# A change to a kernel

A Trainium2 kernel in raw Bass. Each change is traced through the code before it is run; then its result is given, and at the end why.

## The inputs

From the reference program:

~~~python
D_MODEL = 1024
BATCH = 1
SEQ = 128
DEPTH = 2
DEC_BATCH = 1
DEC_SEQ = 128
PAST_LEN = 128
F32 = jnp.float32
GRID_W = 64
HEAD_DIM = 64
HEADS_PER_GROUP = D_MODEL // (4 * HEAD_DIM)
MIX_WIDTH = 4 * HEADS_PER_GROUP * HEAD_DIM
WIN_HEADS = HEADS_PER_GROUP
WIN_KV_HEADS = WIN_HEADS // 2
WINDOW = 128
BLOCK = 128
DIFF_HEADS = HEADS_PER_GROUP
DIFF_HALF = HEAD_DIM // 2
MLA_HEADS = HEADS_PER_GROUP
MLA_Q_RANK = 3 * D_MODEL // 16
MLA_KV_RANK = D_MODEL // 8
MLA_NOPE = HEAD_DIM
MLA_ROPE = HEAD_DIM // 2
MLA_VDIM = HEAD_DIM
NA_HEADS = HEADS_PER_GROUP
NA_ROWS = 8
NA_COLS = 16
D_FF = ((8 * D_MODEL // 3 + 127) // 128) * 128
N_EXPERTS = 8
TOP_K = 2
D_FF_EXPERT = 7 * D_MODEL // 2
ROPE_THETA = 10000.0
EPS = 1e-6
NEG_INF = -1e30
DENSE_KEY_LIMIT = 2048
Q_BLOCK = 128
IN_WIDTH = sum(IN_SIZES)
kernel_name = 'hybrid_diffusion_parallel_heads_step'
~~~

The reference program's inputs, by name, type and shape:

~~~text
x_prompt: float32 [1, 128, 1024]
x_sample: float32 [1, 128, 1024]
cache_win_k: float32 [1, 2, 2, 128, 64]
cache_win_v: float32 [1, 2, 2, 128, 64]
cache_diff_k: float32 [1, 2, 4, 128, 64]
cache_diff_v: float32 [1, 2, 4, 128, 64]
cache_mla_ckv: float32 [1, 2, 128, 128]
cache_mla_kpe: float32 [1, 2, 128, 32]
cache_na_k: float32 [1, 2, 4, 128, 64]
cache_na_v: float32 [1, 2, 4, 128, 64]
c: float32 [1, 1024]
c_ctx: float32 [1024]
w_ada: float32 [2, 1024, 6144]
b_ada: float32 [2, 6144]
norm_mix_pre: float32 [2, 1024]
norm_mix_post: float32 [2, 1024]
norm_ffn_pre: float32 [2, 1024]
norm_ffn_post: float32 [2, 1024]
w_in: float32 [2, 1024, 2400]
w_o: float32 [2, 1024, 1024]
win_sink: float32 [2, 4]
diff_lq1: float32 [2, 32]
diff_lk1: float32 [2, 32]
diff_lq2: float32 [2, 32]
diff_lk2: float32 [2, 32]
diff_subln: float32 [2, 64]
mla_q_norm: float32 [2, 192]
mla_kv_norm: float32 [2, 128]
mla_wuq: float32 [2, 192, 384]
mla_wukv: float32 [2, 128, 512]
na_rpb: float32 [2, 4, 15, 31]
ffn_w_gate: float32 [1, 1024, 2816]
ffn_w_up: float32 [1, 1024, 2816]
ffn_w_down: float32 [1, 2816, 1024]
moe_router: float32 [1, 1024, 8]
moe_w_gate: float32 [1, 8, 1024, 3584]
moe_w_up: float32 [1, 8, 1024, 3584]
moe_w_down: float32 [1, 8, 3584, 1024]
~~~

## The kernel

This version passes the check below. Parts that the changes do not touch are left out, as marked.

~~~python
import math
from contextlib import ExitStack
import numpy as np
import concourse.bass as bass
from concourse import mybir
F32 = mybir.dt.float32
F32R = mybir.dt.float32r
I32 = mybir.dt.int32
ALU = mybir.AluOpType
ACT = mybir.ActivationFunctionType
AX = mybir.AxisListType.X
P = 128
D = 1024
KT = D // P
# ... lines 15 to 17 left out
HD = 64
# ... lines 19 to 33 left out
QA, KA, VA, QB, KB, VB, CQ, CKV, KPE, QD, KD, VD = 0, 256, 384, 512, 768, 1024, 1280, 1472, 1600, 1632, 1888, 2144
# ... lines 35 to 38 left out
KEYS = {"A": 0, "B0": 1, "B1": 2, "D": 3, "C": 5, "rope": 7}
QZ = {"A": 0, "B0": 1, "B1": 2, "D": 3, "C": 4, "rope": 5}
O_COL = {"A": 0, "B0": 256, "B1": 384, "C": 512, "D": 768}
K_WK, K_DK, K_NK, K_CKV, K_KPE, K_N = 0, 128, 384, 640, 768, 800
V_W, V_D, V_N, V_ALL = 0, 128, 384, 640
R_SINK, R_LAM, R_SUB, R_QN, R_KVN, R_N = 0, 4, 132, 196, 388, 516
ITEMS = ["A", "B0", "B1", "D", "C"]
FIRST = [["A", "B0", "B1", "D", "K", "C1"], ["A", "B0", "B1", "D", "Dc", "K", "BM", "C1"]]
LATER = ["C2", "C3", "C4", "C5"]
PREP = [FIRST[0] + LATER, FIRST[1] + LATER]
PREP_BANK = [{"A": 0, "B0": 2, "B1": 4, "D": 0, "K": 2, "C1": 4},
             {"A": 1, "B0": 3, "B1": 5, "D": 1, "Dc": 3, "K": 5, "BM": 1, "C1": 3}]
SCALE = {"A": HD ** -0.5, "B0": 32 ** -0.5, "B1": 32 ** -0.5, "D": HD ** -0.5, "C": 96 ** -0.5}
def constants():
# ... lines 53 to 63 left out
    for width, cc, sc in ((64, C_COS64, C_SIN64), (32, C_COS32, C_SIN32)):
        h = width // 2
        inv = np.float32(10000.0) ** (-np.arange(0, h, 2, dtype=np.float32) / np.float32(h))
        for half, pos in ((0, i // GRID_W), (1, i % GRID_W)):
# ... lines 68 to 70 left out
            c[:, sc + o:sc + o + h] = np.concatenate([-np.sin(ang), np.sin(ang)], 1)
# ... lines 72 to 135 left out
def program(nc, ins, outs):
# ... lines 137 to 140 left out
    with ExitStack() as ctx:
# ... lines 142 to 153 left out
        y_hi, y_lo = region_r("y_hi", 5120, [P, D]), region_r("y_lo", 9216, [P, D])
        back = region_r("back", 8704, [P, 2, P])
        cst = sb("cst", [P, C_N])
        x = sb("x", [P, 2, D])
        xn = sb("xn", [P, 2, D])
        x_hi_at = nc.sbuf_base
        x_hi = sb("x_hi", [P, 2, D], F32R)
        probs = nc.alloc_sbuf_tensor_at("probs", [P, 2, 4, 256], F32, offset=x_hi_at)
        x_lo = sb("x_lo", [P, 2, D], F32R)
# ... lines 163 to 170 left out
        small = sb("small", [P, 256])
        otmp = sb("otmp", [P, 256])
        sm = sb("sm", [P, 2, 32])
        lam = sb("lam", [P, 8])
        qz_at = nc.sbuf_base
        qz = sb("qz", [P, 6, 2, 4, P])
# ... lines 177 to 185 left out
        keys = [region[:, o1 + 1024 * s:o1 + 1024 + 2048 * s] for s in range(2)]
        o2 = o1 + 3072
        v_mla = [region[:, o2 + 256 * s:o2 + 256 + 512 * s] for s in range(2)]
        bm = region[:, o2 + 768:o2 + 1280]
# ... lines 190 to 195 left out
        pt_sb = [proj[1][:, QB:QB + 512], proj[1][:, QD:QD + 512]]
        ct = [xn[:, s, 512:1024] for s in range(2)]
        hT = [region[:, D * s:D * (s + 1)] for s in range(2)]
        hrow = [region[:, 2048 + D * s:2048 + D * (s + 1)] for s in range(2)]
        sil = region[:, 4096:4608]
        hid = region[:, 4608:5120]
        acc = [region[:, 6144 + D * s:6144 + D * (s + 1)] for s in range(2)]
# ... lines 203 to 205 left out
        hTn = [region[:, o1 + D * s:o1 + D * (s + 1)] for s in range(2)]
        rt = region[:, 8960:9152].rearrange("p (a b) -> p a b", a=12)
        rtr = region[:, 9152:9216].rearrange("p (k e) -> p k e", k=KT)
        kp4 = [xn[:, 0, 384:512], xn[:, 1, 0:128], xn[:, 1, 128:256]]
# ... lines 210 to 214 left out
        ps = ctx.enter_context(nc.psum_tensor("ps", [P, 8, 512], F32))
# ... lines 216 to 239 left out
        scores, sm_bias, probs_ready, pT, pt_evac, o_mm, o_evac = (sem(n) for n in ("scores", "softmax_bias", "probs_ready", "probs_T", "probs_T_evac", "o_mm", "o_evac"))
# ... lines 241 to 247 left out
        m_sil, m_h, m_T, m_hi, m_lo = (sem(n) for n in ("moe_silu", "moe_h", "moe_hT", "moe_h_hi", "moe_h_lo"))
        m_y0, m_y1, m_c, m_acc = (sem(n) for n in ("moe_y_half0", "moe_y_half1", "moe_comb", "moe_acc"))
        out_ctx = [sem("out_ctx0"), sem("out_ctx1")]
        out_x = sem("out_x")
        pool_step, act_step, dve_step = sem("pool_step"), sem("act_step"), sem("dve_step")
        NOUT = 8 * 16
        N_LAYER = (6 + 2 + 6 + 8 + 4) * 16
        def row_ps(m):
            return ps[:, row_bank(m), :]
        def col_ps(l, k):
            return ps[:, COL_BANK.get((l, k), 1), 0:16]
        def np_(s):
            return len(PREP[s])
        def nk_of(s):
            return P * (1 + s)
        def prep_copies(s, step, b):
            nk, k = nk_of(s), keys[s]
            def halves(i, src):
                return [(qz[64 * g:64 * g + 64, i, s, g:4:2, :],
                         ps[64 * g:64 * g + 64, b, src:src + 256].rearrange("p (r q) -> p r q", r=2)) for g in range(2)]
            def quarters(i):
                return [(qz[32 * j:32 * j + 32, i, s, j, :], ps[32 * j:32 * j + 32, b, 0:P]) for j in range(4)]
            def blocks(n, count=1):
                return k[:, KEYS[n] * nk:(KEYS[n] + count) * nk]
            def pairs(n, src, nks):
                return (blocks(n, 2).rearrange("p (r k) -> p r k", r=2)[:, :, nks:nks + src.shape[2]], src)
            if step == "A":
                return halves(QZ["A"], 0) + [(blocks("A"), ps[:, b, 256:256 + nk])]
            if step in ("B0", "B1"):
                return quarters(QZ[step]) + [(blocks(step), ps[:, b, P:P + nk])]
            if step == "D":
                return halves(QZ["D"], 0) + [pairs("D", ps[:, b, 256:512].rearrange("p (r k) -> p r k", r=2), 0)]
            if step == "Dc":
                return [pairs("D", ps[:, b, 0:256].rearrange("p (r k) -> p r k", r=2), P)]
            if step == "C1":
                return [(ct[s][0:96, 0:256], ps[0:96, b, 0:256]), (ct[s][:, 256:256 + nk], ps[:, b, 256:256 + nk])]
# ... lines 284 to 290 stand in the diff
                return [(v_mla[s][:, 0:2 * nk], ps[:, b, 0:2 * nk])]
            return quarters(QZ["rope"])
        def prep_bank(s, k):
            return PREP_BANK[s][PREP[s][k]] if k < len(FIRST[s]) else 6
        def out_view(s):
            return ps[:, 3, 256 * s:256 * s + 256]
        def T_bank(l, which, s):
            return 4 * s if l or which else 2 * s
        def o_T(s):
            return ps[:, 6:8, :] if s == 0 else ps[:, 4:6, :]
        def proj_copies(s, j):
            src = ps[:, 2 + 2 * (j % 2) + s, :]
            o = WIN_N * j
            if j:
                return [(proj[s][:, o:o + WIN_N], src[:, 0:WIN_N])]
            return [(proj[s][:, 0:256].rearrange("p (r g d) -> p r g d", r=2, g=2),
                     src[:, 0:256].rearrange("p (g r d) -> p r g d", r=2, g=2)),
                    (proj[s][:, 256:WIN_N], src[:, 256:WIN_N])]
        def score_view(s):
# ... lines 310 to 315 stand in the diff
            return w_hi[:, slot(c), n] if slot(c) < 2 else w_hi3[:, n]
        def split_lo(c, n):
            return w_lo[:, slot(c), n] if slot(c) < 2 else w_lo3[:, n]
        block = ctx.enter_context(nc.Block())
        @block.sync
        def _(sp):
            def slot_free(r):
                if r < NRAW:
                    return
                before = STREAM[r - NRAW] if r - NRAW < MOE_R else None
                if before is None:
                    sp.wait_ge(lo_done, r - NRAW - MOE_R + MOE_U + 1)
                elif before[0] == "ada":
                    sp.wait_ge(ada_used, ada_end(*before[1:]))
                else:
                    sp.wait_ge(lo_done, SPLIT.index(before) + 1)
            def fetch(slot, dst, src):
                sp.dma_start(dst, src).then_inc(raw_in[slot], 16)
            def rows4(r, src, rows0, cols, col0):
                slot_free(r)
                fetch(r % NRAW, raw[:, r % NRAW, 0:4 * cols].rearrange("p (k n) -> p k n", k=4),
                      src[rows0:rows0 + 512, col0:col0 + cols].rearrange("(k p) n -> p k n", p=P))
            def ffn_gu(slot, w, f):
                fetch(slot, raw[:, slot, :].rearrange("p (k n) -> p k n", k=KT),
                      w[0, :, bass.ds(256 * f, 256)].rearrange("(k p) n -> p k n", p=P))
            def ffn_d(slot, f):
                fetch(slot, raw[:, slot, :].rearrange("p (t n) -> p t n", t=2),
                      fwd[0, bass.ds(256 * f, 256), :].rearrange("(t p) n -> p t n", p=P))
            def load(r):
                what, l, n = STREAM[r]
                if what == "ada":
                    rows4(r, w_ada[l], 512 * (n % 2), 512, 512 * (n // 2))
                elif what == "win":
                    rows4(r, w_in[l], 512 * (n % 2), WIN_N, WIN_N * (n // 2))
                elif what == "wo":
                    rows4(r, w_o[l], 512 * (n % 2), 512, 512 * (n // 2))
# ... lines 352 to 434 left out
        def _(pool):
# ... lines 436 to 448 left out
            def rstd(dst, ssq, eps, done):
                n = ssq.shape[-1]
                link(pool.tensor_scalar(ssq, ssq, eps, None, ALU.add))
                pool.tensor_tensor(dst, ssq, cst[:, C_NEGH:C_NEGH + 1].to_broadcast([P, n]), ALU.pow).then_inc(done, 1)
            def norm_rstd(l, which, s):
                q = 4 * l + 2 * which + s
                pool.wait_ge(nsq, q + 1)
                rstd(stat[:, 3 * q + 2:3 * q + 3], stat[:, 3 * q:3 * q + 1], D * EPS, nrs)
            def post_half(l, s):
                o = 24 + 3 * (4 * l + s)
                pool.wait_ge(psq, sq_count(l, 0, s, 0))
                link(pool.tensor_scalar(stat[:, 120 + o // 3:121 + o // 3], stat[:, o:o + 1], D * EPS, None, ALU.add))
            def post_rstd(l, which, s):
# ... lines 462 to 464 left out
                if which:
                    rstd(stat[:, o + 2:o + 3], stat[:, o:o + 1], D * EPS, prs)
                else:
                    rstd(stat[:, o + 2:o + 3], stat[:, o + 1:o + 2], stat[:, 120 + o // 3:121 + o // 3], prs)
            def layer_loads(l):
                q = in_layer[l]
                if l:
                    pool.wait_ge(o_evac, 10)
                else:
                    pool.wait_ge(hi_done, 2)
                for dst, src in ((kcache[:, K_WK:K_WK + 128], cwk), (kcache[:, K_DK:K_DK + 256], cdk),
                                 (kcache[:, K_NK:K_NK + 256], cnk), (vcache[:, V_W:V_W + 128], cwv),
                                 (vcache[:, V_D:V_D + 256], cdv), (vcache[:, V_N:V_N + 256], cnv)):
                    pool.dma_start(dst.rearrange("p (h d) -> p h d", d=HD),
# ... lines 479 to 481 left out
                for i in range(2):
                    src = wuq_d[l, 96 * i:96 * i + 96, :].rearrange("p (h d) -> p h d", h=4)
                    o = 384 * i
                    pool.dma_start(wuq[0:96, o:o + 256].rearrange("p (h d) -> p h d", h=4), src[:, :, 0:HD]).then_inc(q, 16)
                    pool.dma_start(wuq[0:96, o + 256:o + 384].rearrange("p (h d) -> p h d", h=4), src[:, :, HD:96]).then_inc(q, 16)
                src = wukv_d[l].rearrange("p (h d) -> p h d", h=4)
                pool.dma_start(wukv[:, 0:256].rearrange("p (h d) -> p h d", h=4), src[:, :, 0:HD]).then_inc(q, 16)
                pool.dma_start(wukv[:, 256:512].rearrange("p (h d) -> p h d", h=4), src[:, :, HD:P]).then_inc(q, 16)
# ... lines 490 to 492 left out
                for qr in range(2):
                    for kr in range(2):
                        first = (l * 4 * RPB_R + kr - qr + 7) * RPB_C - (GRID_W - 1) + NA_COLS - 1
                        pool.dma_start(bm[64 * qr:64 * qr + 64, :].rearrange("p (h k) -> p h k", h=4)[:, :, 64 * kr:64 * kr + 64],
                                       bass.AP(tensor=rpb.tensor, offset=first,
                                               ap=[[1, 64], [RPB_R * RPB_C, 4], [1, 64]])).then_inc(q, 16)
            def context_outputs(l):
                pool.wait_ge(win_evac[0], NWIN * (l + 1))
                for o, n, dst in ((KA, 2, nwk), (VA, 2, nwv), (KB, 4, ndk), (VB, 4, ndv), (KD, 4, nnk), (VD, 4, nnv)):
                    pool.dma_start(dst[0, l].rearrange("h t d -> t h d"),
                                   proj[0][:, o:o + n * HD].rearrange("p (h d) -> p h d", d=HD)).then_inc(out_ctx[l], 16)
# ... lines 504 to 506 left out
            for l in range(DEPTH):
                if l == 0:
                    pool.memset(qz[:, 4:6, :, :, :], 0.0)
# ... lines 510 to 513 left out
                pool.memset(qz[:, 0:4, :, :, :], 0.0).then_inc(qz_zero, 1)
                for s in range(2):
# ... lines 516 to 518 left out
                    link(pool.tensor_scalar(stat[:, o + 2:o + 3], stat[:, o:o + 1], 1.0 / QR, EPS, ALU.mult, ALU.add))
                    link(pool.tensor_scalar(stat[:, o + 3:o + 4], stat[:, o + 1:o + 2], 1.0 / P, EPS, ALU.mult, ALU.add))
                    pool.tensor_tensor(stat[:, o + 4:o + 6], stat[:, o + 2:o + 4],
                                       cst[:, C_NEGH:C_NEGH + 1].to_broadcast([P, 2]), ALU.pow).then_inc(crs, 1)
                context_outputs(l)
                for s in range(2):
# ... lines 525 to 527 left out
                    rstd(stat[:, o + 8:o + 12], stat[:, o:o + 4], HD * EPS, drs)
# ... lines 529 to 544 left out
        def _(act):
            split = [0]
            def hi(t, c):
# ... lines 548 to 552 left out
                act.activation(split_hi(c, slice(0, width(c))), raw[:, r % NRAW, 0:width(c)], ACT.Copy).then_inc(hi_done, 1)
# ... lines 554 to 564 left out
            def rows(l, k):
                m = SECTIONS.index((l, k))
                if m >= 2:
                    act.wait_ge(col_T, m - 1)
                act.wait_ge(ada_used, ada_end(l, 4 * k + 3))
                act.activation(mrow[:, m % 2, :], row_ps(m), ACT.Copy).then_inc(row_evac, 1)
            def norm_sq(l, which, s):
# ... lines 572 to 576 left out
                act.activation(xn[:, s, :], x[:, s, :], ACT.Square, accum_out=stat[:, 3 * q:3 * q + 1]).then_inc(nsq, 1)
            def norm_scale(l, which, s):
                q = 4 * l + 2 * which + s
                act.wait_ge(nrs, q + 1)
                for h in range(2):
                    act.activation(xn[:, s, 512 * h:512 * h + 512], x[:, s, 512 * h:512 * h + 512], ACT.Copy,
# ... lines 583 to 596 left out
            def exps(l, i):
                it, s = ITEMS[i // 2], i % 2
                act.wait_ge(sm_bias, 10 * l + i + 1)
                nk = nk_of(s)
                biased = it == "D" and s == 1
                for h in range(4):
                    src = probs[:, s, h, 0:nk] if biased else score_view(s)[:, h, :]
                    last = act.activation(probs[:, s, h, 0:nk], src, ACT.Exp, bias=sm[:, s, 4 + h:5 + h],
                                          scale=1.0 if biased else SCALE[it], accum_out=sm[:, s, 8 + h:9 + h])
                last.then_inc(probs_ready, 1)
                if it == "A":
                    act.wait_ge(sink_d, 2 * l + s + 1)
                    act.activation(sm[:, s, 16:20], sm[:, s, 12:16], ACT.Exp).then_inc(sink_e, 1)
# ... lines 610 to 631 left out
            def gate_rows(l, which, s, b):
                q = 4 * l + 2 * which + s
                act.wait_ge(gb, q + 1)
                act.activation(xn[:, s, :].rearrange("p (a b) -> p a b", a=2), ps[:, b:b + 2, :], ACT.Copy).then_inc(gbs, 1)
            def ffn():
# ... lines 637 to 657 left out
                for f in range(2 * FLOOP, NFF - 1):
                    block(0, FFN_U + 2 + 3 * f, f)
                    if f == 7:
                        rows(1, 1)
# ... lines 662 to 664 left out
                rows(1, 0)
# ... lines 666 to 730 left out
            for l in range(DEPTH):
                if l == 0:
# ... lines 733 to 736 left out
                    rows(0, 1)
                    rows(0, 0)
# ... lines 739 to 742 left out
                else:
# ... lines 744 to 751 left out
                    rows(1, 2)
# ... lines 753 to 760 left out
                def c_sq(s):
                    act.wait_ge(win_evac[s], NWIN * (l + 1))
                    o, r = 192 * s, 48 + 6 * (2 * l + s)
                    act.activation(xn[:, 0, o:o + QR], proj[s][:, CQ:CQ + QR], ACT.Square, accum_out=stat[:, r:r + 1])
# ... lines 765 to 767 left out
                act.activation(kp4[0].rearrange("p (h d) -> p h d", h=4),
                               proj[0][:, KPE:KPE + 32].unsqueeze(1).to_broadcast([P, 4, 32]), ACT.Copy).then_inc(kp4_ready[0], 1)
# ... lines 770 to 775 left out
                if l == 0:
                    rows(0, 2)
                for i in range(10):
                    if i in (4, 8):
                        rows(l, 2 + i // 4)
# ... lines 781 to 805 left out
                rows(l, 5)
# ... lines 807 to 821 left out
        def _(dve):
# ... lines 823 to 827 left out
            def lo(t, c):
# ... lines 829 to 831 left out
                n = slice(0, width(c))
# ... lines 833 to 837 left out
            def b2(v, n):
                return v.unsqueeze(2).to_broadcast([P, v.shape[1], n])
# ... lines 840 to 844 left out
            def init_columns():
                dve.wait_ge(init_T, 1)
                dve.tensor_scalar(gcol[:, :, :, :], ps[:, 4, 0:64].rearrange("p (a l k) -> p a l k", a=4, l=DEPTH), math.sqrt(D), None, ALU.mult)
# ... lines 848 to 850 left out
            def section(l, k):
# ... lines 852 to 855 left out
                if k % 3 == 0:
                    dve.tensor_tensor(mod[:, l, k, :, :], src, b2(bcol[:, l, k, :], 2), ALU.add).then_inc(mod_ready, 1)
                else:
                    link(dve.tensor_tensor(mtmp[:, :, :], src, b2(bcol[:, l, k, :], 2), ALU.add))
                    g = gcol[:, {1: 0, 2: 1, 4: 2, 5: 3}[k], l, :]
                    dve.scalar_tensor_tensor(out=mod[:, l, k, :, :], in0=mtmp[:, :, :], scalar=1.0 if k % 3 == 1 else 0.0,
                                             in1=b2(g, 2), op0=ALU.add, op1=ALU.mult).then_inc(mod_ready, 1)
                dve.wait_ge(mod_ready, sections[0])
            def norm_h(l, which, s):
                q = 4 * l + 2 * which + s
                h = h_of(l, which)[s]
                for k in range(KT):
                    if k % 4 == 0:
                        dve.wait_ge(nT, 2 * q + k // 4 + 1)
                    last = dve.tensor_scalar(h[:, P * k:P * k + P], ps[:, T_bank(l, which, s) + k // 4, P * (k % 4):P * (k % 4) + P],
                                             mod[:, l, 3 * which + 1, k, s:s + 1], mod[:, l, 3 * which, k, s:s + 1],
                                             ALU.mult, ALU.add)
                    if k % 4 == 3:
                        last.then_inc(nh, 1)
            def norm_lo(l, which, s):
                q = 4 * l + 2 * which + s
                for h in range(2):
                    n = slice(512 * h, 512 * h + 512)
                    dve.wait_ge(nhi, 2 * q + h + 1)
                    dve.tensor_sub(x_lo[:, s, n], h_of(l, which)[s][:, n], x_hi[:, s, n]).then_inc(nlo, 1)
            def rope(v, g, w):
                cc, sc = (C_COS64, C_SIN64) if w == 64 else (C_COS32, C_SIN32)
                n = g * w
                t1, t2 = xn[:, 1, 0:n], xn[:, 1, 512:512 + n]
                cos = cst[:, cc:cc + w].unsqueeze(1).to_broadcast([P, g, w])
                sin = cst[:, sc:sc + w].rearrange("p (a b m) -> p a b m", a=2, b=2)
                v4 = v.rearrange("p (g a b m) -> p g a b m", g=g, a=2, b=2)
                t4 = t2.rearrange("p (g a b m) -> p g a b m", g=g, a=2, b=2)
                for a in range(2):
                    for h in range(2):
                        dve.tensor_tensor(t4[:, :, a, h, :], v4[:, :, a, 1 - h, :],
                                          sin[:, a, h, :].unsqueeze(1).to_broadcast([P, g, w // 4]), ALU.mult)
                link(dve.tensor_tensor(t1.rearrange("p (g w) -> p g w", g=g), v.rearrange("p (g w) -> p g w", g=g), cos, ALU.mult))
                return dve.tensor_tensor(v, t1, t2, ALU.add)
            def prep(l, k):
                step, b = PREP[1][k], prep_bank(1, k)
                dve.wait_ge(prep_mm[1], np_(1) * l + k + 1)
                if k == 0:
                    dve.wait_ge(qz_zero, l + 1)
                if step == "BM":
                    mask = cst[:, C_MASK:C_MASK + P].unsqueeze(1).to_broadcast([P, 4, P])
                    dve.tensor_tensor(bm.rearrange("p (h k) -> p h k", h=4), ps[:, b, :].rearrange("p (h k) -> p h k", h=4),
                                      mask, ALU.add).then_inc(prep_evac[1], 1)
                    return
                for dst, src in prep_copies(1, step, b):
                    last = dve.tensor_copy(dst, src)
                last.then_inc(prep_evac[1], 1)
                if step == "C2":
                    dve.wait_ge(prep_evac[1], np_(1) * l + k + 1)
                    rope_small(small[:, P:2 * P]).then_inc(qr_ready, 1)
            def rope_small(v):
                t1, t2 = otmp[:, 0:P], otmp[:, P:2 * P]
                sin = cst[:, C_SIN32:C_SIN32 + 32].rearrange("p (a b m) -> p a b m", a=2, b=2)
                v4 = v.rearrange("p (g a b m) -> p g a b m", g=4, a=2, b=2)
                t4 = t2.rearrange("p (g a b m) -> p g a b m", g=4, a=2, b=2)
                for a in range(2):
                    for h in range(2):
                        dve.tensor_tensor(t4[:, :, a, h, :], v4[:, :, a, 1 - h, :],
                                          sin[:, a, h, :].unsqueeze(1).to_broadcast([P, 4, 8]), ALU.mult)
                link(dve.tensor_tensor(t1.rearrange("p (g w) -> p g w", g=4), v.rearrange("p (g w) -> p g w", g=4),
                                       cst[:, C_COS32:C_COS32 + 32].unsqueeze(1).to_broadcast([P, 4, 32]), ALU.mult))
                return dve.tensor_tensor(v, t1, t2, ALU.add)
            def soft_pre(l, i):
                it, s = ITEMS[i // 2], i % 2
                sc = SCALE[it]
                v = score_view(s)
                dve.wait_ge(scores, 10 * l + i + 1)
# ... lines 928 to 935 stand in the diff
                    return
                link(dve.tensor_reduce(mx, v, AX, ALU.max))
                if it != "A":
                    dve.tensor_scalar(nb, mx, -sc, None, ALU.mult).then_inc(sm_bias, 1)
                    return
                sink = par[:, R_SINK:R_SINK + 4]
                link(dve.scalar_tensor_tensor(out=sm[:, s, 24:28], in0=mx, scalar=sc, in1=sink, op0=ALU.mult, op1=ALU.max))
                dve.tensor_scalar(nb, sm[:, s, 24:28], -1.0, None, ALU.mult).then_inc(sm_bias, 1)
                dve.tensor_sub(sm[:, s, 12:16], sink, sm[:, s, 24:28]).then_inc(sink_d, 1)
            def soft_T(l, i):
                s = i % 2
                dve.wait_ge(pT, 10 * l + i + 1)
                for kb in range(1 + s):
                    last = dve.tensor_copy(pt_sb[kb], ps[:, kb, :])
                last.then_inc(pt_evac, 1)
                if ITEMS[i // 2] == "A":
                    dve.wait_ge(sink_e, 2 * l + s + 1)
                    link(dve.tensor_add(sm[:, s, 8:12], sm[:, s, 8:12], sm[:, s, 16:20]))
                link(dve.reciprocal(sm[:, s, 20:24], sm[:, s, 8:12]))
            def soft_out(l, i):
                it, s = ITEMS[i // 2], i % 2
                n = 10 * l + i + 1
                dve.wait_ge(o_mm, n)
# ... lines 959 to 966 stand in the diff
                dve.wait_ge(o_evac, n)
                ob = xn[:, s, O_COL[it]:O_COL[it] + P].rearrange("p (h d) -> p h d", h=2)
                link(dve.scalar_tensor_tensor(out=ob, in0=t[:, :, 1, :], scalar=lam[:, 4:5], in1=t[:, :, 0, :],
                                              op0=ALU.mult, op1=ALU.add))
                if it == "B1":
                    o4 = xn[:, s, 256:512]
                    link(dve.tensor_mul(otmp[:, :], o4, o4))
                    st = 72 + 12 * (2 * l + s)
                    dve.tensor_reduce(stat[:, st:st + 4], otmp[:, :].rearrange("p (h d) -> p h d", h=4), AX,
                                      ALU.add).then_inc(dsq, 1)
            def gated(l, which, s, j=None):
                q = 4 * l + 2 * which + s
                dve.wait_ge(psq, sq_count(l, which, s, j))
                dve.wait_ge(gbs, q + 1)
                g = xn[:, s, :].rearrange("p (a b) -> p a b", a=2)
                y = ps[:, 2 + 2 * s:4 + 2 * s, :] if q < 6 else acc[s].rearrange("p (a b) -> p a b", a=2)
                if j is None:
                    link(dve.tensor_mul(g, y, g))
                else:
                    link(dve.tensor_mul(g[:, j, :], y[:, j, :], g[:, j, :]))
            def residual(l, which, s):
                q = 4 * l + 2 * which + s
                dve.wait_ge(prs, q + 1)
                dve.scalar_tensor_tensor(out=x[:, s, :], in0=xn[:, s, :], scalar=stat[:, 26 + 3 * q:27 + 3 * q], in1=x[:, s, :],
                                         op0=ALU.mult, op1=ALU.add).then_inc(x_upd, 1)
            def ffn():
                def hidden(f):
                    dve.wait_ge(f_sil, f + 1)
                    dve.tensor_mul(hid.rearrange("p (s n) -> p s n", s=2), ps[:, 6:8, 256:512],
                                   sil.rearrange("p (s n) -> p s n", s=2)).then_inc(f_h, 1)
                def h_rest(f):
                    dve.wait_ge(f_hi, f + 1)
                    dve.tensor_sub(h_lo[:, :], ps[:, 0, :], h_hi[:, :]).then_inc(f_lo, 1)
                def block(t, c, f, begun=False, middle=None):
                    if not begun:
                        lo(t, c)
# ... lines 1003 to 1023 left out
            def route():
# ... lines 1025 to 1028 left out
                rev = cst[:, C_REV8:C_REV8 + 8].unsqueeze(1).to_broadcast([P, 2, NE])
                def first_max(sel, v, m):
                    link(dve.tensor_reduce(m, v, AX, ALU.max))
                    link(dve.tensor_tensor(eq, v, b2(m, NE), ALU.is_equal))
                    link(dve.tensor_tensor(eq, eq, rev, ALU.mult))
# ... lines 1034 to 1040 left out
                link(dve.scalar_tensor_tensor(out=rest, in0=sel1, scalar=-3.0e38, in1=logit, op0=ALU.mult, op1=ALU.add))
# ... lines 1042 to 1046 left out
                link(dve.tensor_scalar(tmp[:, 0, 0:2], ex, 1.0, None, ALU.add))
                link(dve.reciprocal(g1, tmp[:, 0, 0:2]))
                link(dve.tensor_mul(g2, ex, g1))
                link(dve.tensor_tensor(wt, sel1, b2(g1, NE), ALU.mult))
                link(dve.tensor_tensor(tmp, sel2, b2(g2, NE), ALU.mult))
# ... lines 1052 to 1055 left out
                for s in range(2):
                    link(dve.scalar_tensor_tensor(out=tmp[:, s, :], in0=ps[:, 6, 8 * s:8 * s + 8], scalar=1.0,
                                                  in1=mask[:, s, :], op0=ALU.add, op1=ALU.mult))
# ... lines 1059 to 1065 left out
            def picks(p, e):
                iota = cst[:, C_IOTA:C_IOTA + P]
                for s in range(2):
                    dve.tensor_scalar(pick[:, s, :], iota, pos[:, p, s, bass.ds(e, 1)], None, ALU.is_equal)
                    last = dve.tensor_scalar(pickw[:, s, :], iota, pos[:, p, s, bass.ds(e, 1)], comb[:, s, bass.ds(e, 1)],
                                             ALU.is_equal, ALU.mult)
# ... lines 1072 to 1076 left out
            def moe(p):
# ... lines 1078 to 1085 left out
                def y_rest(e):
                    dve.wait_ge(m_y0, e + (8 * p + 1))
                    dve.scalar_tensor_tensor(out=y_lo[:, :].rearrange("p (a b) -> p a b", a=2), in0=ps[:, 2:4, :], scalar=gate,
                                             in1=y_hi[:, :].rearrange("p (a b) -> p a b", a=2), op0=ALU.mult,
# ... lines 1090 to 1133 left out
            for l in range(DEPTH):
                lam_init = 0.8 - 0.6 * math.exp(-0.3 * l)
                if l == 0:
# ... lines 1137 to 1139 left out
                    for s in range(2):
                        dve.wait_ge(nT, 2 * s + 2)
                        last = dve.tensor_tensor(h[s], ps[:, 2 * s:2 * s + 2, :].rearrange("p a (b t) -> p (a b) t", t=P),
                                                 b2(mod[:, 0, 1, :, s], P), ALU.mult)
                    link(last)
                    section(0, 0)
                    for s in range(2):
                        for n in range(2):
                            dve.tensor_tensor(h[s][:, 4 * n:4 * n + 4, :], h[s][:, 4 * n:4 * n + 4, :],
                                              b2(mod[:, 0, 0, 4 * n:4 * n + 4, s], P), ALU.add).then_inc(nh, 1)
# ... lines 1150 to 1171 left out
                link(rope(proj[1][:, QA:QA + 384], 6, 64))
                link(rope(proj[1][:, QB:QB + 512], 16, 32))
                link(rope(proj[1][:, KPE:KPE + 32], 1, 32))
                dve.tensor_copy(kp4[1].rearrange("p (h d) -> p h d", h=4),
                                proj[1][:, KPE:KPE + 32].unsqueeze(1).to_broadcast([P, 4, 32])).then_inc(roped, 1)
                dve.tensor_copy(kp4[2].rearrange("p (h d) -> p h d", h=4),
                                kcache[:, K_KPE:K_KPE + 32].unsqueeze(1).to_broadcast([P, 4, 32])).then_inc(kp4_ready[1], 1)
                for s in range(2):
                    dve.wait_ge(crs, 2 * l + s + 1)
                    r = 48 + 6 * (2 * l + s)
                    for o, n, g, c in ((CQ, QR, R_QN, 4), (CKV, P, R_KVN, 5)):
                        v = proj[s][:, o:o + n]
                        last = dve.scalar_tensor_tensor(out=v, in0=v, scalar=stat[:, r + c:r + c + 1], in1=par[:, g:g + n],
                                                        op0=ALU.mult, op1=ALU.mult)
                    last.then_inc(cnorm, 1)
                dve.wait_ge(cnorm, 2 * l + 2)
                for i in range(2):
                    o = R_LAM + 64 * i
                    last = dve.tensor_tensor_reduce(out=xn[:, 1, 512 + 32 * i:544 + 32 * i], in0=par[:, o:o + 32], in1=par[:, o + 32:o + 64],
                                                    scale=1.0, scalar=0.0, op0=ALU.mult, op1=ALU.add, accum_out=lam[:, i:i + 1])
# ... lines 1192 to 1195 left out
                link(dve.scalar_tensor_tensor(out=lam[:, 4:5], in0=lam[:, 3:4], scalar=-lam_init, in1=lam[:, 2:3],
                                              op0=ALU.add, op1=ALU.subtract))
                link(dve.tensor_scalar(par[:, R_SUB:R_SUB + 64], par[:, R_SUB:R_SUB + 64], (1.0 - lam_init) * math.sqrt(HD), None, ALU.mult))
                soft_pre(l, 0)
                for i in range(10):
# ... lines 1201 to 1208 left out
                    if i in (6, 7):
# ... lines 1210 to 1212 left out
                        o4 = xn[:, s, 256:512].rearrange("p (h d) -> p h d", h=4)
                        st = 80 + 12 * n
                        link(dve.tensor_tensor(o4, o4, b2(stat[:, st:st + 4], HD), ALU.mult))
                        dve.tensor_tensor(o4, o4, par[:, R_SUB:R_SUB + 64].unsqueeze(1).to_broadcast([P, 4, HD]),
                                          ALU.mult).then_inc(o_ready, 1)
# ... lines 1218 to 1256 left out
        def _(pe):
# ... lines 1258 to 1312 left out
            def cols(k, n):
                return slice(n * k, n * k + n)
            def norm_T(l, which, s):
# ... lines 1316 to 1318 left out
                for k in range(KT):
                    if k % 4 == 0:
                        pe.wait_ge(nxn, 2 * q + k // 4 + 1)
                    last = pe.transpose(ps[:, T_bank(l, which, s) + k // 4, cols(k % 4, P)], xn[:, s, cols(k, P)], ident())
# ... lines 1323 to 1328 left out
            def gates(l, which, s, b):
# ... lines 1330 to 1334 left out
                for i in range(KT):
                    last = pe.matmul(ps[:, b + i // 4, cols(i % 4, P)], mod[:, l, k, i, s:s + 1].to_broadcast([P, P]), ident(),
# ... lines 1337 to 1339 left out
            def prep(l, s, k):
                step, b, nk = PREP[s][k], prep_bank(s, k), nk_of(s)
# ... lines 1342 to 1352 left out
                def T(c, src, n=P):
                    return pe.transpose(o[0:n, cols(c, P)], src, ident())
                if step == "A":
# ... lines 1356 to 1360 left out
                elif step in ("B0", "B1"):
# ... lines 1362 to 1366 left out
                elif step == "D":
# ... lines 1368 to 1377 left out
                    last = T(2, pj[:, CKV:CKV + P])
                    if s:
                        last = T(3, kcache[:, K_CKV:K_CKV + P])
                elif step == "C2":
                    pe.wait_ge(in_layer[l], N_LAYER)
                    for r in range(3):
                        for i in range(2):
                            cq = ct[s][0:96, cols(i, P)]
                            if r < 2:
                                last = pe.matmul(o[:, cols(r, P)], wuq[0:96, 384 * i + P * r:384 * i + P * r + P], cq, start=i == 0, stop=i == 1)
                            else:
                                last = pe.matmul(o[:, cols(2, P)], cq, wuq[0:96, 384 * i + 256:384 * i + 384], start=i == 0, stop=i == 1)
                elif step in ("C3", "C4"):
                    for r in range(2):
                        if step == "C3":
                            last = pe.matmul(o[:, 256 * r:256 * r + nk], wukv[:, cols(r, P)], ct[s][:, 256:256 + nk],
                                             start=True, stop=True)
                        elif r <= s:
                            last = pe.matmul(o[:, cols(r, 256)], ct[s][:, 256 + P * r:384 + P * r], wukv[:, 256:512],
                                             start=True, stop=True)
                elif step == "K":
                    pe.wait_ge(kp4_ready[s], l + 1)
                    last = T(0, kp4[s])
                    if s:
                        last = T(1, kp4[2])
                elif step == "C5":
                    if s:
                        pe.wait_ge(qr_ready, l + 1)
                    last = T(0, small[:, P * s:P * s + P])
                else:
                    last = pe.matmul(o, cst[:, C_ANTI:C_ANTI + P], bm, start=True, stop=True)
                last.then_inc(prep_mm[s], 1)
            def item_scores(l, i):
                it, s = ITEMS[i // 2], i % 2
                nk, v = nk_of(s), score_view(s)
                if i == 0:
                    for t in range(2):
# ... lines 1415 to 1427 stand in the diff
                pe.wait_ge(probs_ready, n + 1)
                if n:
                    pe.wait_ge(pt_evac, n)
                if i in (3, 5, 9):
                    pe.wait_ge(mod_ready, SECTIONS.index((l, {3: 2, 5: 3, 9: 4}[i])) + 1)
                for kb in range(1 + i % 2):
                    for h in range(4):
                        last = pe.transpose(ps[:, kb, cols(h, P)], probs[:, i % 2, h, cols(kb, P)], ident())
# ... lines 1436 to 1446 stand in the diff
                    elif it == "D":
                        vs = (proj[s][:, VD + HD * h:VD + HD * h + HD], vcache[:, V_N + HD * h:V_N + HD * h + HD])
                    elif it == "C":
                        vs = [v_mla[s][:, cols(4 * kb + h, HD)] for kb in range(1 + s)]
                    else:
# ... lines 1452 to 1458 stand in the diff
                def some(n):
                    if l == 0:
                        ada(0, n)
                some(8)
                for k in range(3):
                    prep(l, 0, k)
                some(9)
                for k in range(3, 5):
                    prep(l, 0, k)
                prep(l, 1, 0)
                prep(l, 1, 1)
                some(10)
                for k in range(2, 7):
                    prep(l, 1, k)
                prep(l, 0, 5)
                prep(l, 1, 7)
                some(11)
                item_scores(l, 0)
                for i in range(10):
                    if i + 1 < 10:
                        item_scores(l, i + 1)
                    item_T(l, i)
                    if i < 8:
                        prep(l, i % 2, len(FIRST[i % 2]) + i // 2)
                        ada(l, 12 + i)
                    if i in (2, 4, 8):
                        columns(l, {2: 2, 4: 3, 8: 4}[i])
                    item_out(l, i)
            def out_T(l, s):
                pe.wait_ge(o_ready, 2 * l + s + 1)
                pe.wait_ge(o_evac, 10 * l + 9 + s)
                pe.wait_ge(row_evac, SECTIONS.index((l, 4)) + 1)
                for k in range(KT):
                    last = pe.transpose(o_T(s)[:, k // 4, cols(k % 4, P)], xn[:, s, cols(k, P)], ident())
                last.then_inc(oT, 1)
            def out_projection(l):
                out_T(l, 0)
                for j in range(2):
                    for s in range(2):
# ... lines 1498 to 1500 left out
                        for h in range(2):
                            last = products_of(s, wo_u(l, j) + h, [(ps[:, 2 + 2 * s + j, :], *xcols(s, 4 * h + k), cols(k, 512),
# ... lines 1503 to 1513 left out
            def dense():
                def gate_up(t, c, up):
                    products(t, c, [(ps[:, 6 + s, 256 * up:256 * up + 256], *xcols(s, k), cols(k, 256), k == 0, k == KT - 1)
                                    for s in range(2) for k in range(KT)])
                def hidden_T(f):
                    pe.wait_ge(f_h, f + 1)
                    for s in range(2):
                        for r in range(2):
                            last = pe.transpose(ps[:, 0, cols(2 * s + r, P)], hid[:, 256 * s + P * r:256 * s + P * r + P], ident())
                    last.then_inc(f_T, 1)
                def down(t, c, f, first=False, final=False):
                    pe.wait_ge(f_hi, f + 1)
                    pe.wait_ge(f_lo, f + 1)
                    products(t, c, [(ps[:, 2 + 2 * s + n, :], h_hi[:, 256 * s + P * r:256 * s + P * r + P],
                                     h_lo[:, 256 * s + P * r:256 * s + P * r + P], slice(1024 * r + 512 * n, 1024 * r + 512 * n + 512),
# ... lines 1529 to 1538 left out
                for s in range(2):
                    if s:
                        pe.wait_ge(row_evac, SECTIONS.index((0, 5)) + 1)
                    for up in range(2):
                        products_of(s, FFN_U + up,
                                    [(ps[:, 6 + s, 256 * up:256 * up + 256], *xcols(s, k), cols(k, 256), k == 0, k == KT - 1)
# ... lines 1545 to 1573 left out
                for s in range(2):
                    last = products_of(s, c, [(ps[:, 2 + 2 * s + n, :], h_hi[:, 256 * s + P * r:256 * s + P * r + P],
                                               h_lo[:, 256 * s + P * r:256 * s + P * r + P],
                                               slice(1024 * r + 512 * n, 1024 * r + 512 * n + 512), False, r == 1)
# ... lines 1578 to 1580 left out
            def route():
                pe.wait_ge(in_rtr, 16)
                pe.wait_ge(nh, 16)
                for s in range(2):
                    for k in range(KT):
                        last = pe.matmul(ps[:, 4, cols(s, NE)], hT[s][:, cols(k, P)], rtr[:, k, :], start=k == 0, stop=k == KT - 1)
                last.then_inc(r_mm, 1)
                for s in range(2):
                    for k in range(KT):
                        last = pe.transpose(ps[:, 2 * s + k // 4, cols(k % 4, P)], hT[s][:, cols(k, P)], ident())
# ... lines 1591 to 1596 left out
                mask = [rt[:, 5, cols(s, NE)] for s in range(2)]
                for n, pair in enumerate(((up, None), (one, up), (one, one))):
                    for s, m in enumerate(pair):
                        if m is not None:
                            last = pe.matmul(ps[:, 6, cols(n, NE)], m, mask[s], start=s == 0, stop=s == 1 or pair[1] is None)
                last.then_inc(r_pos, 1)
            def moe(p):
                b = MOE_U + 42 * NE * p
                def gather(n):
                    pe.wait_ge(m_pick, n + (9 * p + 1))
                    for k in range(KT):
                        for s in range(2):
                            last = pe.matmul(ps[:, 4 + k // 4, cols(k % 4, P)], hrow[s][:, cols(k, P)], pick[:, s, :],
                                             start=s == 0, stop=s == 1)
                    last.then_inc(m_gath, 1)
                def gate_up(t, c, up):
                    for h in range(2):
                        products(t, c + h, [(ps[:, 6 + up, :], *xcols(0, 4 * h + k), cols(k, 512), h == 0 and k == 0, h == 1 and k == 3)
                                            for k in range(4)])
                def hidden_T(n):
                    pe.wait_ge(m_h, n + 2)
                    for r in range(4):
                        last = pe.transpose(ps[:, 0, cols(r, P)], hid[:, cols(r, P)], ident())
                    last.then_inc(m_T, 1)
                def down(t, c, n, first=False, final=False):
                    pe.wait_ge(m_hi, n + 1)
                    pe.wait_ge(m_lo, n + 1)
                    for h in range(2):
                        products(t, c + h, [(ps[:, 2 + q, :], h_hi[:, cols(2 * h + r, P)], h_lo[:, cols(2 * h + r, P)],
                                             slice(1024 * r + 512 * q, 1024 * r + 512 * q + 512),
                                             first and h == 0 and r == 0, final and h == 1 and r == 1)
                                            for r in range(2) for q in range(2)])
                def combine(e):
# ... lines 1630 to 1632 left out
                    for s in range(2):
                        for h in range(2):
                            pe.matmul(ps[:, 4 - 2 * s + h, :], back[:, s, :], y_hi[:, cols(h, 512)], start=True, stop=False)
                            last = pe.matmul(ps[:, 4 - 2 * s + h, :], back[:, s, :], y_lo[:, cols(h, 512)], start=False, stop=True)
                        last.then_inc(m_c, 1)
                def expert(e, first):
# ... lines 1639 to 1647 left out
                    for t in range(2):
                        pe.transpose(ps[:, 1, cols(t, P)], pick[:, t, :], ident())
# ... lines 1650 to 1679 left out
            for l in range(DEPTH):
# ... lines 1681 to 1699 left out
                for j in range(NWIN):
                    for s in range(2):
                        if j >= 2:
                            pe.wait_ge(win_evac[s], NWIN * l + j - 1)
                        for h in range(2):
                            if j == 0:
                                norm_ready(l, 0, s, h)
                            last = products_of(s, win_u(l, j) + h,
                                               [(ps[:, 2 + 2 * (j % 2) + s, 0:WIN_N], *xcols(s, 4 * h + k), cols(k, WIN_N),
# ... lines 1709 to 1733 left out
_OUTS = [(1, P, D), (1, P, D), (1, DEPTH, 2, P, HD), (1, DEPTH, 2, P, HD), (1, DEPTH, 4, P, HD), (1, DEPTH, 4, P, HD),
         (1, DEPTH, P, P), (1, DEPTH, P, 32), (1, DEPTH, 4, P, HD), (1, DEPTH, 4, P, HD)]
# ... lines 1736 to 1749 left out
~~~

## The check

Each version is built for the chip and then run in the instruction-level simulator with its race detector on. The run must end, and the outputs must be finite and agree with the reference within bounds. A version can fail by a data race, a semaphore race, a deadlock, NaN or inf, wrong values, a read of memory that it has not written, or a refusal by the build. The simulator fills memory that was never written with NaN and refuses most reads of bytes that still belong to an earlier tile. The race detector takes semaphore waits and drains, with what follows from them, as order. Queue order serves between TensorE's matmuls and transposes, except in the row-tile case below; on another engine it does not order a compute instruction's write after an earlier compute instruction's read, whatever the distance. It also counts as data races, when nothing orders them, two engines on one PSUM bank and 32-partition quadrant, reads included; two matmuls from different row tiles of one tiling mode into one bank and quadrant; and two Pool instructions in which different Q7 cores both read or both write the same 16 partitions, the cores being counted from each operand's start partition. A wait on an engine's compute instruction covers its earlier compute instructions. Most reads of SBUF or PSUM bytes last written under another tensor's name are refused, padding included.

## Change 1, to the kernel above

~~~diff
--- before.py
+++ after.py
@@ -284,7 +284,8 @@
             if step == "K":
                 return [(blocks("rope"), ps[:, b, 0:nk])]
             if step == "C2":
-                return [(small[:, P * s:P * s + P], ps[:, b, 256:384])] + halves(QZ["C"], 0)
+                return [(small[:, P * s:P * s + P].rearrange("p (a b d) -> p b a d", a=2, b=2),
+                         ps[:, b, 256:384].rearrange("p (b a d) -> p b a d", a=2, b=2))] + halves(QZ["C"], 0)
             if step == "C3":
                 return [pairs("C", ps[:, b, :].rearrange("p (r k) -> p r k", r=2)[:, :, 0:nk], 0)]
             if step == "C4":
@@ -310,6 +311,8 @@
             if s == 0:
                 return ps[:, 2, :].rearrange("p (h k) -> p h k", h=4)
             return ps[:, 4:6, :].rearrange("p a (b k) -> p (a b) k", b=2)
+        def head_at(it, n):
+            return 2 * (n % 2) + n // 2 if it in ("C", "D") else n
         def width(u):
             return 4 * WIN_N if u < MOE_U and SPLIT[u][0] == "win" else UNIT
         def split_hi(c, n):
@@ -928,8 +931,9 @@
                 mx, nb = sm[:, s, 0:4], sm[:, s, 4:8]
                 if it == "D" and s == 1:
                     pv = probs[:, 1, :, :]
-                    dve.scalar_tensor_tensor(out=pv[:, :, 0:P], in0=v[:, :, 0:P], scalar=sc,
-                                             in1=bm.rearrange("p (h k) -> p h k", h=4), op0=ALU.mult, op1=ALU.add)
+                    for a in range(2):
+                        dve.scalar_tensor_tensor(out=pv[:, 2 * a:2 * a + 2, 0:P], in0=v[:, 2 * a:2 * a + 2, 0:P], scalar=sc,
+                                                 in1=bm.rearrange("p (b a k) -> p a b k", b=2, a=2)[:, a], op0=ALU.mult, op1=ALU.add)
                     link(dve.tensor_scalar(pv[:, :, P:2 * P], v[:, :, P:2 * P], sc, None, ALU.mult))
                     link(dve.tensor_reduce(mx, pv, AX, ALU.max))
                     dve.tensor_scalar(nb, mx, -1.0, None, ALU.mult).then_inc(sm_bias, 1)
@@ -959,8 +963,13 @@
                 o = out_view(s).rearrange("p (h d) -> p h d", h=4)
                 r = b2(sm[:, s, 20:24], HD)
                 if it not in ("B0", "B1"):
-                    dve.tensor_tensor(xn[:, s, O_COL[it]:O_COL[it] + 256].rearrange("p (h d) -> p h d", h=4), o, r,
-                                      ALU.mult).then_inc(o_evac, 1)
+                    xo = xn[:, s, O_COL[it]:O_COL[it] + 256]
+                    if it == "A":
+                        dve.tensor_tensor(xo.rearrange("p (h d) -> p h d", h=4), o, r, ALU.mult).then_inc(o_evac, 1)
+                    else:
+                        dve.tensor_tensor(xo.rearrange("p (b a d) -> p a b d", b=2, a=2), out_view(s).rearrange("p (a b d) -> p a b d", a=2, b=2),
+                                          sm[:, s, 20:24].rearrange("p (a b) -> p a b", a=2).unsqueeze(3).to_broadcast([P, 2, 2, HD]),
+                                          ALU.mult).then_inc(o_evac, 1)
                     return
                 t = otmp[:, :].rearrange("p (h m d) -> p h m d", h=2, m=2)
                 dve.tensor_tensor(otmp[:, :].rearrange("p (h d) -> p h d", h=4), o, r, ALU.mult).then_inc(o_evac, 1)
@@ -1415,13 +1424,18 @@
                         pe.wait_ge(prep_evac[t], np_(t) * l + len(FIRST[t]))
                 if i >= 8:
                     pe.wait_ge(prep_evac[s], np_(s) * (l + 1))
-                for h in range(4):
-                    m = 2 * (h % 2) + h // 2 if it == "A" else h
-                    k = nk * (KEYS[it] + (h // 2 if it in ("C", "D") else 0))
-                    last = pe.matmul(v[:, h, :], qz[:, QZ[it], s, m, :], keys[s][:, k:k + nk], start=True, stop=it != "C")
+                def rows(n):
+                    return slice(64 * (n // 2), 64 * (n // 2) + 64) if s else slice(0, P)
+                for group in ((0, 2), (1, 3)) if s else ((0,), (1,), (2,), (3,)):
+                    for n in group:
+                        h = head_at(it, n)
+                        m = 2 * (h % 2) + h // 2 if it == "A" else h
+                        k = nk * (KEYS[it] + (h // 2 if it in ("C", "D") else 0))
+                        last = pe.matmul(v[:, n, :], qz[rows(n), QZ[it], s, m, :], keys[s][rows(n), k:k + nk], start=True, stop=it != "C")
                     if it == "C":
                         k = nk * KEYS["rope"]
-                        last = pe.matmul(v[:, h, :], qz[:, QZ["rope"], s, h, :], keys[s][:, k:k + nk], start=False, stop=True)
+                        for n in group:
+                            last = pe.matmul(v[:, n, :], qz[rows(n), QZ["rope"], s, n, :], keys[s][rows(n), k:k + nk], start=False, stop=True)
                 last.then_inc(scores, 1)
             def item_T(l, i):
                 n = 10 * l + i
@@ -1436,11 +1450,11 @@
                 last.then_inc(pT, 1)
             def item_out(l, i):
                 it, s = ITEMS[i // 2], i % 2
-                n = 10 * l + i
-                pe.wait_ge(pt_evac, n + 1)
-                if n:
-                    pe.wait_ge(o_evac, n)
-                for h in range(4):
+                pe.wait_ge(pt_evac, 10 * l + i + 1)
+                if l or i:
+                    pe.wait_ge(o_evac, 10 * l + i)
+                for n in range(4):
+                    h = head_at(it, n)
                     if it == "A":
                         vs = (proj[s][:, VA + HD * (h // 2):VA + HD * (h // 2) + HD],
                               vcache[:, V_W + HD * (h // 2):V_W + HD * (h // 2) + HD])
@@ -1452,7 +1466,7 @@
                         g = 2 * int(it[1]) + h // 2
                         vs = (proj[s][:, VB + HD * g:VB + HD * g + HD], vcache[:, V_D + HD * g:V_D + HD * g + HD])
                     for kb in range(1 + s):
-                        last = pe.matmul(out_view(s)[:, cols(h, HD)], pt_sb[kb][:, cols(h, P)], vs[kb],
+                        last = pe.matmul(out_view(s)[:, cols(n, HD)], pt_sb[kb][:, cols(n, P)], vs[kb],
                                          start=kb == 0, stop=kb == s)
                 last.then_inc(o_mm, 1)
             def attention(l):
~~~

### Trace

1. The diff, hunk by hunk.
 - `prep_copies`, step C2: the copy into `small[:, P*s:P*s+P]` becomes a head permutation; the source is bank 6, columns 256:384.
 - New `head_at(it, n)`: maps slot n to a head for C and D, identity otherwise.
 - `soft_pre`, D with s=1: one biased `scalar_tensor_tensor` becomes two, over `probs`, banks 4 and 5, and `bm`.
 - `soft_out`, not B: A keeps its form; C and D write `xn` through a permuted view with three free dims.
 - `item_scores`: for s=1 the contraction is cut to 64 partitions of `qz` and `keys`, in the order (0,2),(1,3); the outputs are slots in banks 4 and 5 (s=0: bank 2). `scores` is still incremented once.
 - `item_out`: `n` becomes the slot, `h` the head; the waits are spelled out.
 - The `item_out` matmul uses slot columns of bank 3 and of `pt_sb`.

2. `head_at` for C and D gives 2*(n%2)+n//2: n=0,1,2,3 → heads 0,2,1,3. Swapping a and b is its own inverse. A, B0 and B1 keep 0,1,2,3.

3. Do the 64 rows hold all the nonzero query data? `halves` writes `qz[64g:64g+64, i, s, g:4:2, :]`, so slots 0,2 live in partitions 0:64 and slots 1,3 in 64:128. `rows(n)` gives 0:64 for n=0,1 and 64:128 for n=2,3.
 - A: m = 2*(h%2)+h//2 gives m=0,2,1,3. n=0,1 read slots 0,2 in the low half; n=2,3 read slots 1,3 in the high half. All match.
 - D: m=h=0,2,1,3, the same pairs. The key block is `KEYS + h//2`: blocks 3,4,3,4, as the head demands.
 - C: the same slots in `QZ["C"]`, key blocks 5,6,5,6.
 - B0/B1: `quarters` puts slot j in partitions 32j:32j+32, so slots 0,1 are low and 2,3 high. Matches.
The dropped halves held zeros from `pool.memset(qz...)`, so the sums do not change.

4. Is the rope part in step with the slots? It uses `qz[rows(n), QZ["rope"], s, n, :]`, slot n at partitions 32n. So slot n must hold head head_at(n). The C2 destination is `small` viewed `(a b d)`, the source `(b a d)`, both reordered to b a d: position 2a+b receives source head 2b+a. Position 1 receives head 2, position 2 receives head 1. C5 then transposes `small`, and `quarters` puts the result at 32j. For s=1, `rope_small` comes between, but its cos and sin are broadcast alike over four heads, so permuting commutes. The rope keys are four copies of one 32-wide vector (`to_broadcast([P, 4, 32])`), so any quarter serves. Both s take the permutation through `prep_copies`, and s=0 also uses slot n. In step.

5. Row tiles and banks. For s=1, `score_view` is `ps[:, 4:6, :]` split as `(a b) k` with b=2, so n=0,1 lie in bank 4 and n=2,3 in bank 5. Rows 0:64 write only bank 4 and rows 64:128 only bank 5. Could two row tiles meet in one bank? Group (0,2) writes banks 4,5 from tiles 0,64; group (1,3) does the same. The Trainium skill's PSUM page warns that different row tiles may not hit one bank together; here each has its own bank, for every item i=1,3,5,7,9. The operands start at 0 or 64 on both sides, which is a legal tile position.

6. Accumulation in C, s=1 (i=9). Order: n=0 start (bank 4), n=2 start (bank 5), rope n=0, rope n=2 with stop, then n=1 and n=3 start. The PSUM page says a starting matmul clears written bits over the whole bank; n=1 clears bank 4 only after n=0 has taken its rope add. At no time are two groups open in one bank. The data of n=0 survives, since only bits are cleared.

7. Neighbours on banks 4 and 5. The full-row prep writes there (B1 and C1 of s=0 in bank 4, B1 and K of s=1 in bank 5) are evacuated before the i==0 wait on `prep_evac[t]`. For i=3: `item_scores(3)` is issued after `item_T(1)`, which waited `probs_ready` ≥ 2, hence after the exps of item 1 read both banks. `out_T(l,1)` rewrites them after `o_evac` ≥ 10l+10. Does the single `scores` increment cover tile 0, being on n=3 in tile 64? The TensorE page says matmuls complete in program order and one increment on the last is sound; the check also lets a wait cover earlier instructions. Closed.

8. `soft_pre`, D s=1. a=0 writes slots 0,1 with in1 = `bm` `(b a k)` at a=0, b=0,1: heads 0,2. a=1 writes slots 2,3 with heads 1,3. Each operand is [P,2,128]. Only one input is PSUM. The pair has no link between, but the outputs are disjoint; the following `link(dve.tensor_scalar(...))` completes after both, before `tensor_reduce` reads `pv`. `bm` was written by this engine and is ordered through `prep_evac[1]`, TensorE's wait and `scores`.

9. Middle path. `exps` and the maxima in `sm` run per slot. `item_T` transposes slot h into `cols(h, P)`, so `pt_sb` columns are slots, and `cols(n, P)` agrees. `vs` keeps h: for D `VD + HD*h`, for C `4*kb+h`, both the true head. Output column n holds head h's result. The waits: `10*l+i+1` and `10*l+i` under `if l or i` equal the old n+1, n and `if n`. Reusing `n` as slot does no harm since the waits no longer read it.

10. `soft_out`, C and D. in0 `(a b d)` reads slot 2a+b; out `(b a d)` writes head 2b+a; the factor `sm[:, s, 20:24]` as `(a b)` takes slot 2a+b. Slot 1 goes to columns 128:192, head 2. Shapes are [P,2,2,64] each. Are three free dims legal on this instruction? The VectorE operand page gives its layout as three 3-D patterns, and the SBUF page says partitions come from a start address and channel count, apart from the step pairs, so three free dims fit. Increment unchanged: one `o_evac` per item, then `return`.

11. C2 operands: both sides [P,2,2,32], three free dims. `proj_copies` already copies `p r g d` shapes. `small` is written whole, 128 columns, so C5 and `rope_small` read nothing unwritten.

12. The layer-1 `qz` memset's wait is in lines left out; `scores` counts are unchanged, so whatever it waits for has the same meaning.

13. Weighing. No fault was found. The riskiest new access is the pair of 64-row tiles running at once in `item_scores`, closed by the `score_view` line `ps[:, 4:6, :].rearrange("p a (b k) -> p (a b) k", b=2)`, which keeps each tile in its own bank. The head permutation is consistent through C2, rope, bias, values and output. The forecast is that the version passes, with a small remainder for builder rules on the new views.

Verdict before the run: it passes the check (chance of passing: 87 in 100).

### Result

The version passed the check. It also gave the right result on a Trainium2 chip.

## Why change 1 passed

A near version failed with a data race:

~~~text
PsumBankConflict: PSUM bank conflict (core 0): PE WRITE(ps) and the earlier PE WRITE(ps) both use PSUM bank 4, partitions 0-31, and nothing orders them: the earlier instruction is PE instruction #418 and engine PE is only synchronized with PE instructions through #399. PSUM collision: two Tensor Engine matmuls from different row tiles (stationary operands at SBUF partitions 0 and 32, tiling mode 32x128) write the same PSUM bank quadrant (partitions 0-127 and 0-127) without ordering. The PE array runs different row tiles of one tiling mode concurrently; on trn2 this is NRT error 1004 (PSUM_COLLISION) at 4 or more fp32 columns per matmul and silently wrong sums at 1-2 columns.
[cut]
~~~

From that version to this one:

~~~diff
--- before.py
+++ after.py
@@ -285,5 +285,6 @@
                 return [(blocks("rope"), ps[:, b, 0:nk])]
             if step == "C2":
-                return [(small[:, P * s:P * s + P], ps[:, b, 256:384])] + halves(QZ["C"], 0)
+                return [(small[:, P * s:P * s + P].rearrange("p (a b d) -> p b a d", a=2, b=2),
+                         ps[:, b, 256:384].rearrange("p (b a d) -> p b a d", a=2, b=2))] + halves(QZ["C"], 0)
             if step == "C3":
                 return [pairs("C", ps[:, b, :].rearrange("p (r k) -> p r k", r=2)[:, :, 0:nk], 0)]
@@ -1424,18 +1425,16 @@
                 if i >= 8:
                     pe.wait_ge(prep_evac[s], np_(s) * (l + 1))
-                def rows(size, g):
-                    return slice(size * g, size * g + size) if s else slice(0, P)
-                for n in (0, 2, 1, 3):
-                    h = head_at(it, n)
-                    m = 2 * (h % 2) + h // 2 if it == "A" else h
-                    k = nk * (KEYS[it] + (h // 2 if it in ("C", "D") else 0))
-                    p = rows(32, h) if it in ("B0", "B1") else rows(64, m % 2)
-                    last = pe.matmul(v[:, n, :], qz[p, QZ[it], s, m, :], keys[s][p, k:k + nk], start=True, stop=it != "C")
-                if it == "C":
-                    k = nk * KEYS["rope"]
-                    for n in (0, 2, 1, 3):
+                def rows(n):
+                    return slice(64 * (n // 2), 64 * (n // 2) + 64) if s else slice(0, P)
+                for group in ((0, 2), (1, 3)) if s else ((0,), (1,), (2,), (3,)):
+                    for n in group:
                         h = head_at(it, n)
-                        p = rows(32, h)
-                        last = pe.matmul(v[:, n, :], qz[p, QZ["rope"], s, h, :], keys[s][p, k:k + nk], start=False, stop=True)
+                        m = 2 * (h % 2) + h // 2 if it == "A" else h
+                        k = nk * (KEYS[it] + (h // 2 if it in ("C", "D") else 0))
+                        last = pe.matmul(v[:, n, :], qz[rows(n), QZ[it], s, m, :], keys[s][rows(n), k:k + nk], start=True, stop=it != "C")
+                    if it == "C":
+                        k = nk * KEYS["rope"]
+                        for n in group:
+                            last = pe.matmul(v[:, n, :], qz[rows(n), QZ["rope"], s, n, :], keys[s][rows(n), k:k + nk], start=False, stop=True)
                 last.then_inc(scores, 1)
             def item_T(l, i):
~~~

The riskiest place is `item_scores` for s=1, where a cut contraction puts matmuls in different row tiles. The deciding rule, given by the PSUM skill page and the message alike, is that two row tiles of one tiling mode must not write one bank and quadrant unordered.

`score_view` keeps slots 0,1 in bank 4 and slots 2,3 in bank 5. The line `slice(64 * (n // 2), 64 * (n // 2) + 64) if s` ties the tile to the slot: slots 0,1 use row tile 0 and slots 2,3 row tile 64, so each bank sees one tile.

The near version cut B0 and B1 with `rows(32, h)`. Slots 0 and 1 then sat at partitions 0 and 32, both writing bank 4. That is what the message names: bank 4, stationary operands at 0 and 32, tiling mode 32x128. The item is not named; B0 with s=1, i=3, is likely, being met first.

Its rope part used `rows(32, h)` too: slot 1 held head 2 at partition 64, and slot 0 head 0 at partition 0, again in bank 4 (not run). The C2 permutation moves slot n's rope query to partitions 32n, so the 64-row cut serves there as well. Rows outside the slot's quarter are zero from the memset of `qz[:, 4:6]`.

The trace in hindsight. The forecast was right. Step 5 decided it: rows 0:64 write only bank 4 and rows 64:128 only bank 5, for every odd item, which is the very line the near version broke. Step 4, on the rope slots, closes the other half, and step 6 closes the accumulation order in C. Step 12 rested on left-out lines and said so. The pass settles for the builder and simulator the doubt in step 10 over three free dims; the chip run, with the right result, settles it there too.

To carry over. When a matmul's contraction is cut to part of the partitions, list for each output slot its row tile and its PSUM bank, rope or other accumulating terms included, and check that no bank and quadrant is written unordered from two row tiles of one tiling mode.
